# A change to a kernel

A Trainium2 kernel in raw Bass. Each change is traced through the code before it is run; then its result is given, and at the end why.

## The inputs

From the reference program:

~~~python
D_MODEL = 1024
BATCH = 1
SEQ = 512
DEPTH = 2
HEAD_DIM = 64
ROPE_THETA = 10000.0
NORM_EPS = 1e-6
BLOCK = 128
NEG_INF = -1e30
A_Q_HEADS = 8
A_KV_HEADS = 2
A_HALF_WINDOW = 128
B_GROUPS = ((128, 1), (512, 4), (2048, 16))
B_HEADS_PER_GROUP = 4
MOE_GROUPS = 4
EXPERTS_PER_GROUP = 8
N_EXPERTS = MOE_GROUPS * EXPERTS_PER_GROUP
EXPERT_TOP_K = 2
D_EXPERT = 256
MOE_CHUNK = 1024
A_Q_DIM = A_Q_HEADS * HEAD_DIM
A_KV_DIM = A_KV_HEADS * HEAD_DIM
B_DIM = B_HEADS_PER_GROUP * HEAD_DIM
IN_SPLITS = [A_Q_DIM, A_KV_DIM, A_KV_DIM] + [B_DIM] * (3 * len(B_GROUPS)) + [D_MODEL, D_MODEL]
D_IN = sum(IN_SPLITS)
IN_OFFSETS = [int(v) for v in np.cumsum(IN_SPLITS)[:-1]]
kernel_name = 'hybrid_gqa_dilated_hmoe_encoder'
_drawn_inputs = setup_inputs
def setup_inputs(seed: int = 0) -> dict:
    key = jax.random.key(seed)
    ks = jax.random.split(key, 16)
    f32 = jnp.float32
    nrm = lambda k, shape, scale: jax.random.normal(k, shape, f32) * scale
    return {
        'x': jax.random.normal(ks[0], (BATCH, SEQ, D_MODEL), f32),
        'attn_norm_g': 1.0 + nrm(ks[1], (DEPTH, D_MODEL), 0.01),
        'w_in': nrm(ks[2], (DEPTH, D_MODEL, D_IN), D_MODEL ** -0.5),
        'a_sink': nrm(ks[3], (DEPTH, A_Q_HEADS), 0.5),
        'w_branch_a': nrm(ks[4], (DEPTH, A_Q_DIM, D_MODEL), A_Q_DIM ** -0.5),
        'w_branch_b': nrm(ks[5], (DEPTH, B_DIM, D_MODEL), B_DIM ** -0.5),
        'w_out': nrm(ks[6], (DEPTH, D_MODEL, D_MODEL), D_MODEL ** -0.5),
        'ffn_norm_g': 1.0 + nrm(ks[7], (DEPTH, D_MODEL), 0.01),
        'w_router_group': nrm(ks[8], (DEPTH, D_MODEL, MOE_GROUPS), D_MODEL ** -0.5),
        'b_router_group': nrm(ks[9], (DEPTH, MOE_GROUPS), 0.01),
        'w_router_expert': nrm(ks[10], (DEPTH, D_MODEL, N_EXPERTS), D_MODEL ** -0.5),
        'b_router_expert': nrm(ks[11], (DEPTH, N_EXPERTS), 0.01),
        'w_exp_gate': nrm(ks[12], (DEPTH, N_EXPERTS, D_MODEL, D_EXPERT), D_MODEL ** -0.5),
        'w_exp_up': nrm(ks[13], (DEPTH, N_EXPERTS, D_MODEL, D_EXPERT), D_MODEL ** -0.5),
        'w_exp_down': nrm(ks[14], (DEPTH, N_EXPERTS, D_EXPERT, D_MODEL), D_EXPERT ** -0.5),
        'final_norm_g': 1.0 + nrm(ks[15], (D_MODEL,), 0.01),
    }
def setup_inputs(seed=0):
    import zlib
    import numpy as np
    out = dict(_drawn_inputs(seed))
    spreads = {}
    factors = {'attn_norm_g': 3.298,
     'a_sink': 64.0,
     'b_router_expert': 2.694,
     'final_norm_g': 32.805,
     'b_router_group': 6.032}
    for name, (base, spread) in spreads.items():
        noise = np.random.default_rng([zlib.crc32(name.encode()), seed]).standard_normal(out[name].shape)
        drawn = base * np.exp(spread * noise) if base else spread * noise
        out[name] = __import__('jax').numpy.asarray(drawn.astype(out[name].dtype))
    for name, factor in factors.items():
        out[name] = (out[name] * factor).astype(out[name].dtype)
    return out
~~~

## The kernel

This version passes the check below. Parts that the changes do not touch are left out, as marked.

~~~python
import math
from contextlib import ExitStack
import concourse.bass as bass
from concourse import mybir
FP32 = mybir.dt.float32
F32R = mybir.dt.float32r
BF16 = mybir.dt.bfloat16
I32 = mybir.dt.int32
U32 = mybir.dt.uint32
ALU = mybir.AluOpType
ACT = mybir.ActivationFunctionType
AX = mybir.AxisListType
P = 128
T = 512
TT = T // P
D = 1024
KD = D // P
DH = 64
EPS = 1e-6
SCALE = DH ** -0.5
NE = 32
NGRP = 4
EPG = NE // NGRP
# ... lines 24 to 32 stand in the diff
BLOCK_B = [(V, 0), (V, 1), (V, 2), (R, 0), (R, 1), (R, 2), (R, 3), (R, 4), (R, 5)]
BLOCKS = [BLOCK_A, BLOCK_B, BLOCK_B]
QKV = [(b, kind, idx) for b, blk in enumerate(BLOCKS) for kind, idx in blk]
NQ = len(QKV)
NGATE = 3 * KD
NOUT = 8
NT = NQ + NGATE + NOUT
# ... lines 40 to 43 left out
NSTEP_A, NSTEP_B = 16, 4
# ... lines 45 to 47 left out
    order, turned = [], [0]
# ... lines 49 to 54 left out
    order += [("turn", waiting.pop()), ("tile", nxt)]
# ... lines 56 to 60 left out
        last = nxt
# ... lines 62 to 75 left out
ORDER = attention_order()
K_ORDER = [6, 7, 0, 1, 2, 3, 4, 5]
C_COS, C_SIN, C_ID, C_TRI, C_ONE, C_IOTA = 0, 512, 1024, 1152, 1280, 1408
C_TOK = C_IOTA + CAP
C_THR = C_TOK + 8
C_END = C_THR + 8
MA, MB = 3 * P, T + 2 * P
# ... lines 83 to 88 stand in the diff
        return -(-n // 32) * 32
    KB = 1024
    base = after(nc.sbuf_base)
    R_X, R_C, R_W, R_H, R_Q, R_S = (base + n * KB for n in (0, 16, 31, 79, 135, 183))
# ... lines 93 to 101 left out
    g_col = par[:, KD * NLOG + NLOG:KD * NLOG + NLOG + KD]
# ... lines 103 to 114 stand in the diff
    o_lo = at("o_lo", R_H + 44 * KB, [6, T], F32R)
    qk_a = at("qk_a", R_Q, [5, T], FP32)
# ... lines 117 to 125 left out
    m_hi = at("m_hi", R_Q, [KD, T], F32R)
    m_lo = at("m_lo", R_Q + 16 * KB, [KD, T], F32R)
# ... lines 128 to 150 stand in the diff
        return cst[:, a:a + n]
    ident = c(C_ID, P)
    _w = [0]
    def word(n, *shape):
        a = _w[0]
        _w[0] += n
        v = rt[:, a:a + n]
        if len(shape) == 2:
            v = v.rearrange("p (a b) -> p a b", b=shape[1])
        if len(shape) == 3:
# ... lines 161 to 167 stand in the diff
    top_g = word(TT * 8, TT, 8)
    idx_g = word(TT * 8, TT, 8)
# ... lines 170 to 177 left out
    oh8 = word(TT * 2 * EPG, TT, 2, EPG)
# ... lines 179 to 191 stand in the diff
    nm2 = small[:, 32:36]
    rsum = small[:, 36:40]
# ... lines 194 to 196 left out
    with ctx:
        bank = [ctx.enter_context(nc.psum_tensor(f"bank{i}", [P, T], FP32)) for i in range(8)]
        def sem(name):
            return ctx.enter_context(nc.semaphore(name))
        def sems(*names):
            return [sem(n) for n in names]
        cst_ld, par_ld, gr_ld = sems("cst_ld", "par_ld", "gr_ld")
        x_ld = sems(*(f"x_ld{t}" for t in range(TT)))
        raw_ld = sems("raw_ld0", "raw_ld1")
        hi_ok, lo_ok, w_used = sems("hi_ok", "lo_ok", "w_used")
        x_ok, sq_ok, ms_ok, rt_ok, rs_ok, xn_ok, xt_ok = sems("x_ok", "sq_ok", "ms_ok", "rt_ok", "rs_ok", "xn_ok", "xt_ok")
        hhi_ok, hlo_ok = sems("hhi_ok", "hlo_ok")
        pj_act, pj_dve, sn_ok, rope_ok, vt_ok, v_ok = sems("pj_act", "pj_dve", "sn_ok", "rope_ok", "vt_ok", "v_ok")
        sw_ld = sems("sw_ld0", "sw_ld1")
        sc_ok, mx_ok, ex_ok, pr_ok, tr_ok = sems("sc_ok", "mx_ok", "ex_ok", "pr_ok", "tr_ok")
        pta_ok, ptd_ok, pv_ok, ohi_ok, olo_ok = sems("pta_ok", "ptd_ok", "pv_ok", "ohi_ok", "olo_ok")
# ... lines 213 to 236 stand in the diff
                (("sp", nc.sync), ("act", nc.scalar), ("pe", nc.tensor), ("dve", nc.vector), ("pool", nc.gpsimd))}
# ... lines 238 to 242 left out
        def hold(eng, s, value):
            eng.wait_ge(s, value)
            eng.sem_inc(held[eng.engine], 1)
# ... lines 246 to 254 left out
        def _(sp):
            for t in range(TT):
                sp.dma_start(x[:, t, :], x_in[t * P:(t + 1) * P, :]).then_inc(x_ld[t], 16)
            def load_tile(l, i):
                if i >= 2:
                    need(sp, hi_ok, l * NT + i - 1)
                    need(sp, lo_ok, l * NT + i - 1)
                else:
# ... lines 263 to 282 stand in the diff
                    return
                r = ROPES[i]
                hold(sp, pj_act, l * NQ + i + 1)
                if r >= 2:
                    sp.wait_ge(rope_ok, l * ROPES[NQ] + r - 1)
                for q in range(4):
                    sp.dma_start(swp[q * 32:q * 32 + 32, r % 2, :], pj[(q ^ 1) * 32:(q ^ 1) * 32 + 32, r % 2, :]).then_inc(sw_ld[r % 2], 16)
            with sp.Fori(0, L) as l:
                for i in range(NT):
                    if 4 <= i < NQ + 4:
                        swap_halves(l, i - 4)
                    load_tile(l, i)
# ... lines 295 to 312 stand in the diff
                    sp.dma_start(dn[0][:, :, :, :].rearrange("p e k n -> p e (k n)"),
# ... lines 314 to 321 stand in the diff
                        sp.dma_start(yld[:, k, t, :], y_rows[k * T + t * P:k * T + (t + 1) * P, :]).then_inc(yl_ld[k][t], 16)
            for t in range(TT):
                sp.wait_ge(fin_ok, t + 1)
                sp.dma_start(out[t * P:(t + 1) * P, :], yld[:, 1, t, :]).then_inc(out_st, 16)
            sp.wait_ge(out_st, TT * 16)
# ... lines 327 to 330 left out
        def _(pe):
# ... lines 332 to 340 left out
            def project(dst, i, k0=0, src=(h_hi, h_lo), kn=KD):
                for k in range(kn):
                    last = three(dst, wt(i, k0 + k), (src[0][:, k, :], src[1][:, k, :]), k == 0, k == kn - 1)
                return last
# ... lines 345 to 352 stand in the diff
                    pe.wait_ge(xn_ok, l * TT + t + 1)
# ... lines 354 to 528 left out
                pe.wait_ge(rk_ok, l + 1)
# ... lines 530 to 621 stand in the diff
                    down(0, ov_dn)
                    pe.wait_ge(ov_y, q + 1)
                overflow(pe, l, more_experts)
        @block.scalar
# ... lines 626 to 633 stand in the diff
                if i >= 2:
                    act.wait_ge(w_used, l * NT + it * 6 + i - 1)
                run(w_hi[i % 2][:, :], raw[:, i % 2, :], ACT.Copy).then_inc(hi_ok, 1)
            def square(t, l):
                act.wait_ge(x_ok, l * TT + t + 1)
# ... lines 639 to 654 left out
            with act.Fori(0, L) as l:
# ... lines 656 to 744 left out
                def copy_xtr(t, l=l):
                    act.wait_ge(xtr_ok, l * TT + t + 1)
                    run(xtr[:, 0:4, t * P:(t + 1) * P], bank[2 * (t % 2)][:, :].rearrange("p (k n) -> p k n", k=4),
                        ACT.Copy).then_inc(xtra_ok, 1)
# ... lines 749 to 751 left out
                for t in range(TT):
# ... lines 753 to 760 stand in the diff
                run(ge, ge, ACT.Exp).then_inc(ra_ok, 1)
# ... lines 762 to 798 stand in the diff
            square(TT - 1, L)
# ... lines 800 to 803 left out
        def _(dve):
            v = nc.vector
            tt, ts, stt = v.tensor_tensor, v.tensor_scalar, v.scalar_tensor_tensor
# ... lines 807 to 813 left out
            v.memset(rounds_i[0:1, :], 0)
# ... lines 815 to 821 stand in the diff
            def split_lo(l, i, it=0):
                need(dve, hi_ok, l * NT + it * 6 + i + 1)
                tt(w_lo[i % 2][:, :], raw[:, i % 2, :], w_hi[i % 2][:, :].bitcast(FP32), ALU.subtract).then_inc(lo_ok, 1)
            def mean(t, n):
                one = slice(t, t + 1)
                dve.wait_ge(sq_ok, n + 1)
                ts(ms[:, one], ss[:, one], 1.0 / D, EPS, ALU.mult, ALU.add).then_inc(ms_ok, 1)
            def rstd(one, n):
# ... lines 830 to 835 left out
                v.drain()
                ts(nt2[:, one], nt2[:, one], -0.5, 1.5, ALU.mult, ALU.add)
# ... lines 838 to 846 stand in the diff
                if t:
                    mean(t - 1, t - 1)
                    rstd(slice(t - 1, t), t - 1).then_inc(rs_ok, 1)
            masks_in()
            v.drain()
            with dve.Fori(0, L) as l:
# ... lines 853 to 963 left out
                for i in range(NQ + NGATE + 3, NT):
                    split_lo(l, i)
                    if i == NQ + NGATE + 5:
# ... lines 967 to 973 stand in the diff
                for t in range(TT):
# ... lines 975 to 1051 left out
                v.drain()
                ts(rankm, rankm, -NEVER, None, ALU.add)
# ... lines 1054 to 1104 stand in the diff
                v.drain()
                v.tensor_copy(rounds_i[0:1, bass.ds(2 * l, 2)], rounds_f[0:1, :])
                v.drain()
# ... lines 1108 to 1160 stand in the diff
            rstd(slice(TT - 1, TT), 2 * L * TT + TT - 1).then_inc(rs_ok, 1)
# ... lines 1162 to 1164 left out
        def _(pool):
# ... lines 1166 to 1170 left out
            with pool.Fori(0, L) as l:
# ... lines 1172 to 1188 left out
                with pool.Fori(0, KD // 2) as it:
                    for half in range(2):
                        n = l * KD + it * 2 + half
                        need(pool, br_ok, n + 2)
                        g.tensor_tensor(mab[:, half, 0, :], mab[:, half, 0, :], mab[:, half, 1, :], ALU.add).then_inc(sum_ok, 1)
                        pool.wait_ge(mhi_ok, n + 1)
                        g.tensor_tensor(m_lo[:, bass.ds(it * 2 + half, 1), :].rearrange("p o n -> p (o n)"), mab[:, half, 0, :],
# ... lines 1196 to 1220 stand in the diff
    cos, sin = np.cos(ang).T.astype(np.float32), np.sin(ang).T.astype(np.float32)
# ... lines 1222 to 1225 left out
    k[:, C_TRI:C_TRI + P] = np.triu(np.ones((P, P)), 1)
# ... lines 1227 to 1234 stand in the diff
    ma = np.where(np.abs(np.arange(-P, 2 * P)[None, :] - q) <= 128, 0.0, off)
# ... lines 1236 to 1241 left out
def lay_out(np, w):
    w_in, L = w["w_in"], w["w_in"].shape[0]
# ... lines 1244 to 1248 left out
    for i, (b, kind, idx) in enumerate(QKV):
# ... lines 1250 to 1273 left out
    def up(a):
        return a.reshape(L, NE, KD, P, FE).transpose(0, 1, 3, 2, 4)
    gu_w = np.concatenate([up(w["w_exp_gate"]), up(w["w_exp_up"])], axis=-1).reshape(L * PAIRS, 2, P, KD * 2 * FE)
    dn_w = w["w_exp_down"].reshape(L, NE, 2, P, D).transpose(0, 1, 3, 2, 4).reshape(L * PAIRS, 2, P, 2 * D)
# ... lines 1278 to 1282 left out
    order = [h for j in range(4) for h in (j, j + 4)]
# ... lines 1284 to 1291 stand in the diff
    import concourse.bacc as bacc
# ... lines 1293 to 1302 left out
~~~

## The check

Each version is built for the chip and then run in the instruction-level simulator with its race detector on. The run must end, and the outputs must be finite and agree with the reference within bounds. A version can fail by a data race, a semaphore race, a deadlock, NaN or inf, wrong values, a read of memory that it has not written, or a refusal by the build. The simulator fills memory that was never written with NaN and refuses most reads of bytes that still belong to an earlier tile.

## Change 1, to the kernel above

~~~diff
--- before.py
+++ after.py
@@ -24,9 +24,10 @@
 FE = 256
 CAP = 64
 PAIRS = NE // 2
-BIG = 4096.0
 NEVER = 1000.0
 NLOG = NGRP + NE
+RING = 3
+MORE_AT = {s: sum(1 for n in range(2, PAIRS) if n % RING == s) for s in range(RING)}
 PARAMS = KD * NLOG + NLOG + 2 * KD + 8
 V, R = "v", "rope"
 BLOCK_A = [(V, 0), (R, 4), (R, 0), (R, 1), (R, 2), (R, 3)]
@@ -83,6 +84,7 @@
 def hybrid_encoder(nc, x_in, stream, gu_w, dn_w, params, g_rows, consts, masks, out):
     L = stream.shape[0]
     y_rows = nc.dram_tensor("y_rows", (2 * T, D), FP32, kind="Internal").ap()
+    h2_rows = nc.dram_tensor("h2_rows", (T, D), FP32, kind="Internal").ap()
     def at(name, offset, shape, dt):
         return nc.alloc_sbuf_tensor_at(name, [P, *shape], dt, offset=offset)
     def after(n):
@@ -103,12 +105,15 @@
     g2_col = par[:, KD * NLOG + NLOG + KD:KD * NLOG + NLOG + 2 * KD]
     sink = par[:, PARAMS - 8:PARAMS]
     nsink = at("nsink", o, [8], FP32); o = after(o + 32)
+    info = at("info", o, [TT, 2, NE], F32R); o = after(o + 4 * TT * 2 * NE)
+    idx_y = at("idx_y", o, [PAIRS], I32); o = after(o + 4 * PAIRS)
+    idx_h = at("idx_h", o, [PAIRS], I32); o = after(o + 4 * PAIRS)
     small = at("small", o, [288], FP32); o = after(o + 4 * 288)
     gl8 = small[:, 96:128].rearrange("p (t n) -> p t n", n=8)
     cum = small[:, 128:288].rearrange("p (t n) -> p t n", n=NE)
-    assert o <= R_W, o
-    gu = [at("gu0", R_W, [2, KD, 2 * FE], FP32), at("gu1", R_H, [2, KD, 2 * FE], FP32)]
-    dn = [at("dn0", R_W + 32 * KB, [2, 2, D], FP32), at("dn1", R_H + 32 * KB, [2, 2, D], FP32)]
+    assert o <= R_C + 15 * KB - 64, o
+    gu = [at(f"gu{i}", r, [2, KD, 2 * FE], FP32) for i, r in enumerate((R_W, R_H, R_Q))]
+    dn = [at(f"dn{i}", r + 32 * KB, [2, 2, D], FP32) for i, r in enumerate((R_W, R_H, R_Q))]
     h_hi = at("h_hi", R_H, [KD, T], F32R)
     h_lo = at("h_lo", R_H + 16 * KB, [KD, T], F32R)
     o_hi = at("o_hi", R_H + 32 * KB, [6, T], F32R)
@@ -128,23 +133,21 @@
     sg = at("sg", R_Q + 32 * KB, [2, 2, T], FP32)
     mab = at("mab", R_Q + 40 * KB, [2, 2, T], FP32)
     xn = at("xn", R_Q, [TT, D], FP32)
-    h2_hi = at("h2_hi", R_Q, [TT, D], F32R)
-    h2_lo = at("h2_lo", R_Q + 16 * KB, [TT, D], F32R)
-    yb = at("yb", R_Q + 32 * KB, [2, D], FP32)
-    xn2 = yb
-    junk = at("junk", R_Q + 44 * KB, [2, D], BF16)
     g_row = at("g_row", R_Q + 40 * KB, [D], FP32)
-    sel = at("sel", R_Q + 40 * KB, [2, TT, P], F32R)
-    z = at("z", R_Q + 44 * KB, [FE], FP32)
-    zt = at("zt", R_Q + 45 * KB, [2, P], FP32)
-    sil = at("sil", R_Q + 46 * KB, [FE], FP32)
     yld = at("yld", R_Q, [2, TT, D], FP32)
     raw = at("raw", R_S, [2, 1024], FP32)
     w_hi = [at(f"w_hi{i}", R_S + (8 + 8 * i) * KB, [1024], F32R) for i in range(2)]
     w_lo = [at(f"w_lo{i}", R_S + (12 + 8 * i) * KB, [1024], F32R) for i in range(2)]
     xtr = at("xtr", R_S + 8 * KB, [KD, T], FP32)
     xg = at("xg", R_S + 8 * KB, [D], FP32)
-    xgt = at("xgt", R_S + 12 * KB, [KD, P], FP32)
+    yb = at("yb", R_S + 12 * KB, [D], FP32)
+    xgt = at("xgt", R_H + 48 * KB, [2, KD, P], FP32)
+    xn2 = [at(f"xn2_{t}", R_H + 48 * KB + 4 * KB * t, [D], FP32) for t in range(2)] + [at("xn2_2", R_S, [D], FP32)]
+    z = at("z", R_S, [FE], FP32)
+    zt = at("zt", R_S + 1 * KB, [2, P], FP32)
+    sil = at("sil", R_S + 2 * KB, [FE], FP32)
+    junk = at("junk", R_S + 4 * KB, [2, D], BF16)
+    sel = at("sel", R_S + 4 * KB, [2, TT, P], F32R)
     rt = at("rt", R_S + 16 * KB, [2048], FP32)
     mask_f32 = at("mask_f32", R_W, [MA + TT * T + 2 * P], FP32)
     def c(a, n):
@@ -161,7 +164,7 @@
             v = v.rearrange("p (a b c) -> p a b c", b=shape[1], c=shape[2])
         return v
     rankm = word(TT * NE, TT, NE)
-    info = word(TT * 2 * NE, TT, 2, NE)
+    wts = word(TT * 8, TT, 8)
     elog = word(TT * NE, TT, NE)
     lgt = word(T)
     lsc = word(TT * NLOG, TT, NLOG)
@@ -179,13 +182,10 @@
     asg = word(TT * NE, TT, NE)
     rtmp = elog
     ge = word(TT * NGRP, TT, NGRP)
-    wts = word(TT * 8, TT, 8)
     assert _w[0] <= 2048, _w[0]
     more = small[:, 40:48]
     rounds_f = small[:, 48:50]
     rounds_i = at("rounds_i", R_C + 15 * KB - 64, [2 * 4], I32)
-    idx_row = at("idx_row", R_C + 15 * KB - 32, [2], I32)
-    wslot = small[:, 52:54]
     ss, ms, rs = small[:, 0:4], small[:, 4:8], small[:, 8:12]
     nt1, nt2 = small[:, 12:16], small[:, 16:20]
     nmx, den, es = small[:, 20:24], small[:, 24:28], small[:, 28:32]
@@ -213,24 +213,21 @@
         sig_ok, br_ok, sum_ok, mhi_ok, mlo_ok = sems("sig_ok", "br_ok", "sum_ok", "mhi_ok", "mlo_ok")
         om_ok, xo_ok = sems("om_ok", "xo_ok")
         xtr_ok, xtra_ok, xtrd_ok = sems("xtr_ok", "xtra_ok", "xtrd_ok")
-        h2_ok, h2hi_ok, h2lo_ok = sems("h2_ok", "h2hi_ok", "h2lo_ok")
+        h2_ok, h2_st0, h2_st = sems("h2_ok", "h2_st0", "h2_st")
         lgt_ok, lgs_ok, lg_ok, rd_ok, ra_ok, rk_ok, lgd_ok, route_ok = sems(
             "lgt_ok", "lgs_ok", "lg_ok", "rd_ok", "ra_ok", "rk_ok", "lgd_ok", "route_ok")
-        piece_ld = sem("piece_ld")
-        gu_ld, dn_ld = sems("gu_ld0", "gu_ld1"), sems("dn_ld0", "dn_ld1")
-        sel_ok, ga_ok, xga_ok, xgd_ok, xgt_ok, xta_ok, xtd_ok = sems(
-            "sel_ok", "ga_ok", "xga_ok", "xgd_ok", "xgt_ok", "xta_ok", "xtd_ok")
+        first_gu, first_dn = sems("first_gu0", "first_gu1"), sems("first_dn0", "first_dn1")
+        gu_ld, dn_ld = sems(*(f"gu_ld{i}" for i in range(RING))), sems(*(f"dn_ld{i}" for i in range(RING)))
+        sel_ok, inf_ok, ix_ok, xg_ld, xgt_ok, xtd_ok = sems("sel_ok", "inf_ok", "ix_ok", "xg_ld", "xgt_ok", "xtd_ok")
         gu_ok, sil_ok, z_ok, zt_ok, zte_ok, dn_ok, ya_ok, yd_ok = sems(
             "gu_ok", "sil_ok", "z_ok", "zt_ok", "zte_ok", "dn_ok", "ya_ok", "yd_ok")
-        inf_ok, ix_ok = sems("inf_ok", "ix_ok")
-        ysc = sems("ysc0", "ysc1")
+        ysc = sem("ysc")
         yl_ld = [sems(*(f"yl_ld{k}_{t}" for t in range(TT))) for k in range(2)]
         fin_ok, out_st = sems("fin_ok", "out_st")
-        ov_ld, ov_sel, ov_inf, ov_ga, ov_xg, ov_xt, ov_xe, ov_gu, ov_sil, ov_z, ov_zt, ov_ze, ov_dn, ov_y, ov_sc = sems(
-            *("ov_" + n for n in ("ld", "sel", "inf", "ga", "xg", "xt", "xe", "gu", "sil", "z", "zt", "ze", "dn", "y", "sc")))
-        ahead = {hi_ok: 1, lo_ok: 1, dn_ok: 1, z_ok: 1, ya_ok: 1, yd_ok: 1, sig_ok: 1, br_ok: 1, mlo_ok: 1, pv_ok: 1,
-                 mx_ok: 1, ysc[0]: 16, ysc[1]: 16, ov_sc: 16}
-        MASK_PARTS = ((ysc[0], 0, MA), (ysc[1], MA, MA + 2 * T), (ov_sc, MA + 2 * T, MA + TT * T + 2 * P))
+        ov_ld, ov_sel, ov_inf, ov_ix, ov_ga, ov_xt, ov_xe, ov_gu, ov_sil, ov_z, ov_zt, ov_ze, ov_dn, ov_y, ov_sc = sems(
+            *("ov_" + n for n in ("ld", "sel", "inf", "ix", "ga", "xt", "xe", "gu", "sil", "z", "zt", "ze", "dn", "y", "sc")))
+        ahead = {hi_ok: 1, lo_ok: 1, sig_ok: 1, br_ok: 1, mlo_ok: 1, pv_ok: 1, mx_ok: 1, ysc: 16, xg_ld: 16, ov_sc: 16}
+        MASK_PARTS = ((ysc, 0, MA), (xg_ld, MA, MA + 2 * T), (ov_sc, MA + 2 * T, MA + TT * T + 2 * P))
         def need(eng, s, value):
             eng.wait_ge(s, value + ahead[s])
         held = {e.engine: sem(f"held_{n}") for n, e in
@@ -263,20 +260,23 @@
                     need(sp, hi_ok, l * NT)
                     need(sp, lo_ok, l * NT)
                 sp.dma_start(raw[:, i % 2, :], stream[bass.ds(l, 1), i, :, :].rearrange("o p n -> p (o n)")).then_inc(raw_ld[i % 2], 16)
-            def load_gu(l, p, s):
+            def load_gu(l, p):
+                s = p % RING
                 sp.dma_start(gu[s][:, :, :, :].rearrange("p e k n -> p e (k n)"),
                              gu_w[bass.ds(l * PAIRS + p, 1), :, :, :].rearrange("o e p n -> p (o e) n")).then_inc(gu_ld[s], 16)
-            def load_dn(l, p, s):
+            def load_dn(l, p):
+                s = p % RING
                 sp.dma_start(dn[s][:, :, :, :].rearrange("p e k n -> p e (k n)"),
                              dn_w[bass.ds(l * PAIRS + p, 1), :, :, :].rearrange("o e p n -> p (o e) n")).then_inc(dn_ld[s], 16)
-            def load_piece(l, n):
+            def load_piece(l, p, n):
                 if n < 8:
                     e, k = divmod(n, 4)
-                    dst, src = gu[0][:, e, 2 * k:2 * k + 2, :].rearrange("p k n -> p (k n)"), gu_w[bass.ds(l * PAIRS, 1), e, :, k * D:(k + 1) * D]
+                    dst, src = gu[p][:, e, 2 * k:2 * k + 2, :].rearrange("p k n -> p (k n)"), gu_w[bass.ds(l * PAIRS + p, 1), e, :, k * D:(k + 1) * D]
+                    done = first_gu[p]
                 else:
                     e, f = divmod(n - 8, 2)
-                    dst, src = dn[0][:, e, f, :], dn_w[bass.ds(l * PAIRS, 1), e, :, f * D:(f + 1) * D]
-                done = {7: gu_ld[0], 11: dn_ld[0]}.get(n, piece_ld)
+                    dst, src = dn[p][:, e, f, :], dn_w[bass.ds(l * PAIRS + p, 1), e, :, f * D:(f + 1) * D]
+                    done = first_dn[p]
                 sp.dma_start(dst, src.rearrange("o p n -> p (o n)")).then_inc(done, 16)
             def swap_halves(l, i):
                 if QKV[i][1] == V:
@@ -295,18 +295,22 @@
                     if i == NQ + 3:
                         need(sp, pv_ok, (l + 1) * STEPS)
                     if NQ + 3 <= i < NQ + 3 + 12:
-                        load_piece(l, i - NQ - 3)
-                sp.wait_ge(w_used, l * NT + NQ + NGATE)
-                load_gu(l, 1, 1)
-                load_dn(l, 1, 1)
-                with sp.Fori(1, PAIRS // 2) as it:
-                    for s in range(2):
-                        sp.wait_ge(gu_ok, l * PAIRS + 2 * it + s - 1)
-                        load_gu(l, 2 * it + s, s)
-                        need(sp, dn_ok, l * PAIRS + 2 * it + s - 1)
-                        load_dn(l, 2 * it + s, s)
+                        load_piece(l, 0, i - NQ - 3)
+                    if i == NQ + NGATE + 2:
+                        sp.wait_ge(w_used, l * NT + NQ + NGATE)
+                    if NQ + NGATE + 2 <= i < NQ + NGATE + 6:
+                        for n in range(3):
+                            load_piece(l, 1, 3 * (i - NQ - NGATE - 2) + n)
+                sp.wait_ge(w_used, (l + 1) * NT)
+                for p in range(2, PAIRS):
+                    if p >= RING:
+                        sp.wait_ge(gu_ok, l * PAIRS + p - RING + 1)
+                    load_gu(l, p)
+                    if p >= RING:
+                        sp.wait_ge(dn_ok, l * PAIRS + p - RING + 1)
+                    load_dn(l, p)
                 def more_experts(r, p, q):
-                    need(sp, dn_ok, (l + 1) * PAIRS)
+                    sp.wait_ge(dn_ok, (l + 1) * PAIRS)
                     need(sp, ov_sc, q * 16)
                     sp.dma_start(gu[0][:, :, :, :].rearrange("p e k n -> p e (k n)"),
                                  gu_w[bass.ds(l * PAIRS + p, 1), :, :, :].rearrange("o e p n -> p (o e) n")).then_inc(ov_ld, 16)
@@ -314,8 +318,7 @@
                                  dn_w[bass.ds(l * PAIRS + p, 1), :, :, :].rearrange("o e p n -> p (o e) n")).then_inc(ov_ld, 16)
                 overflow(sp, l, more_experts)
                 total = sp.value_load(rounds_i[0:1, bass.ds(2 * l + 3, 1)], min_val=0, max_val=7 * PAIRS * 2)
-                for s in range(2):
-                    need(sp, ysc[s], (l + 1) * PAIRS * 8)
+                need(sp, ysc, (l + 1) * PAIRS * 16)
                 need(sp, ov_sc, total * 16)
                 for t in range(TT):
                     for k in range(2):
@@ -345,8 +348,7 @@
             def keep_busy(dst, times):
                 for _ in range(times):
                     mm(dst, ident, c(C_COS, dst.shape[-1]), start=True, stop=True)
-            for s in (dn_ok, pv_ok):
-                pe.sem_inc(s, ahead[s])
+            pe.sem_inc(pv_ok, ahead[pv_ok])
             pe.wait_ge(cst_ld, 16)
             with pe.Fori(0, L) as l:
                 for t in range(TT):
@@ -530,92 +532,84 @@
                 mm(bank[6][:, 0:(TT + 1) * NE], c(C_ONE, P), cum[:, :, :], start=True, stop=False)
                 mm(bank[6][:, 0:TT * NE], c(C_TRI, P), asg[:, :, :], start=False, stop=True).then_inc(lgd_ok, 1)
                 keep_busy(bank[7][:, :], 2)
-                def gather(s, e0, info_done, done):
-                    read_info(s, e0, info_done)
-                    gather_rows(s, done)
-                def read_info(s, e0, info_done):
+                def read_info(s, e0, done):
                     for t in range(TT):
-                        last = mm(bank[5][:, 2 * P:2 * P + 4], sel[:, s, t, :].bitcast(FP32), info[:, t, :, bass.ds(e0, 2)],
+                        last = mm(bank[6][:, 2 * P:2 * P + 4], sel[:, s, t, :], info[:, t, :, bass.ds(e0, 2)],
                                   start=t == 0, stop=t == TT - 1)
-                    last.then_inc(info_done, 1)
-                def gather_rows(s, done):
-                    for t in range(TT):
-                        for half in range(2):
-                            for n, part in enumerate((h2_hi, h2_lo)):
-                                last = mm(bank[half][:, :], sel[:, s, t, :], part[:, t, half * T:(half + 1) * T],
-                                          start=t == 0 and n == 0, stop=t == TT - 1 and n == 1)
                     last.then_inc(done, 1)
                 def turn(done):
                     for k in range(KD):
                         last = nc.tensor.transpose(bank[2 + k // 4][:, (k % 4) * P:(k % 4 + 1) * P], xg[:, k * P:(k + 1) * P], ident)
                     last.then_inc(done, 1)
-                def up(s, done):
+                def up(b, x_s, w_s, done):
                     for k in range(KD):
                         for e in range(2):
-                            last = mm(bank[4][e * CAP:(e + 1) * CAP, :], xgt[:, k, e * CAP:(e + 1) * CAP], gu[s][:, e, k, :],
+                            last = mm(bank[b][e * CAP:(e + 1) * CAP, :], xgt[:, x_s, k, e * CAP:(e + 1) * CAP], gu[w_s][:, e, k, :],
                                       start=k == 0, stop=k == KD - 1)
                     last.then_inc(done, 1)
                 def turn_z(done):
                     for f in range(2):
-                        last = nc.tensor.transpose(bank[5][:, f * P:(f + 1) * P], z[:, f * P:(f + 1) * P], ident)
+                        last = nc.tensor.transpose(bank[6][:, f * P:(f + 1) * P], z[:, f * P:(f + 1) * P], ident)
                     last.then_inc(done, 1)
-                def down(s, done):
+                def down(w_s, done):
                     for half in range(2):
                         for f in range(2):
                             for e in range(2):
-                                last = mm(bank[6 + half][e * CAP:(e + 1) * CAP, :], zt[:, f, e * CAP:(e + 1) * CAP],
-                                          dn[s][:, e, f, half * T:(half + 1) * T], start=f == 0, stop=f == 1)
+                                last = mm(bank[4 + half][e * CAP:(e + 1) * CAP, :], zt[:, f, e * CAP:(e + 1) * CAP],
+                                          dn[w_s][:, e, f, half * T:(half + 1) * T], start=f == 0, stop=f == 1)
                     last.then_inc(done, 1)
                 n0 = l * PAIRS
-                pe.wait_ge(piece_ld, (l + 1) * 10 * 16)
-                pe.wait_ge(sel_ok, n0 + 1)
-                pe.wait_ge(h2lo_ok, l * TT + TT)
-                gather_rows(0, ga_ok)
+                def landed(first, later, n):
+                    if n < 2:
+                        pe.wait_ge(first[n], (l + 1) * (8 if first is first_gu else 4) * 16)
+                    else:
+                        nth = sum(1 for p in range(2, n) if p % RING == n % RING)
+                        pe.wait_ge(later[n % RING], (l * MORE_AT[n % RING] + nth + 1) * 16)
+                def where(n):
+                    pe.wait_ge(sel_ok, n0 + n + 1)
+                    if n:
+                        pe.wait_ge(ix_ok, n0 + n)
+                    read_info(n % 2, 2 * n, inf_ok)
+                def rows_in(n):
+                    need(pe, xg_ld, (n0 + n + 1) * 16)
+                    if n:
+                        pe.wait_ge(xtd_ok, n0 + n)
+                    turn(xgt_ok)
+                def down_pair(n):
+                    pe.wait_ge(zte_ok, n0 + n + 1)
+                    landed(first_dn, dn_ld, n)
+                    if n:
+                        pe.wait_ge(ya_ok, n0 + n)
+                        pe.wait_ge(yd_ok, n0 + n)
+                    down(n % RING, dn_ok)
                 pe.wait_ge(route_ok, l + 1)
-                read_info(0, 0, inf_ok)
-                keep_busy(bank[7][:, :], 1)
-                pe.wait_ge(xga_ok, n0 + 1)
-                pe.wait_ge(xgd_ok, n0 + 1)
-                turn(xgt_ok)
-                keep_busy(bank[7][:, :], 1)
-                def pair(it, s, last_pair=False):
-                    n = n0 + 2 * it + s
-                    pe.wait_ge(xta_ok, n + 1)
-                    pe.wait_ge(xtd_ok, n + 1)
-                    pe.wait_ge(gu_ld[s], (l * (PAIRS // 2) + it + 1) * 16)
-                    need(pe, z_ok, n)
-                    up(s, gu_ok)
-                    if not last_pair:
-                        pe.wait_ge(sel_ok, n + 2)
-                        gather(1 - s, 2 * (2 * it + s + 1), inf_ok, ga_ok)
-                    need(pe, z_ok, n + 1)
-                    if not last_pair:
-                        pe.wait_ge(ix_ok, n + 2)
+                where(0)
+                where(1)
+                keep_busy(bank[7][:, :], 4)
+                rows_in(0)
+                for n in range(PAIRS):
+                    pe.wait_ge(xtd_ok, n0 + n + 1)
+                    landed(first_gu, gu_ld, n)
+                    up(n % 2, n % 2, n % RING, gu_ok)
+                    if n + 1 < PAIRS:
+                        rows_in(n + 1)
+                    if n:
+                        down_pair(n - 1)
+                    pe.wait_ge(z_ok, n0 + n + 1)
                     turn_z(zt_ok)
-                    if not last_pair:
-                        pe.wait_ge(xga_ok, n + 2)
-                        pe.wait_ge(xgd_ok, n + 2)
-                        turn(xgt_ok)
-                    pe.wait_ge(zte_ok, n + 1)
-                    pe.wait_ge(dn_ld[s], (l * (PAIRS // 2) + it + 1) * 16)
-                    need(pe, ya_ok, n)
-                    need(pe, yd_ok, n)
-                    down(s, dn_ok)
-                with pe.Fori(0, PAIRS // 2 - 1) as it:
-                    pair(it, 0)
-                    pair(it, 1)
-                pair(PAIRS // 2 - 1, 0)
-                pair(PAIRS // 2 - 1, 1, True)
+                    if n + 2 < PAIRS:
+                        where(n + 2)
+                down_pair(PAIRS - 1)
                 def more_experts(r, p, q):
-                    need(pe, ya_ok, n0 + PAIRS)
-                    need(pe, yd_ok, n0 + PAIRS)
+                    pe.wait_ge(ya_ok, n0 + PAIRS)
+                    pe.wait_ge(yd_ok, n0 + PAIRS)
                     pe.wait_ge(ov_sel, q + 1)
-                    gather(0, 2 * p, ov_inf, ov_ga)
-                    pe.wait_ge(ov_xg, q + 1)
+                    read_info(0, 2 * p, ov_inf)
+                    pe.wait_ge(ov_ga, (q + 1) * 16)
                     turn(ov_xt)
                     pe.wait_ge(ov_xe, q + 1)
                     pe.wait_ge(ov_ld, (q + 1) * 32)
-                    up(0, ov_gu)
+                    up(0, 0, 0, ov_gu)
                     pe.wait_ge(ov_z, q + 1)
                     turn_z(ov_zt)
                     pe.wait_ge(ov_ze, q + 1)
@@ -626,8 +620,7 @@
         def _(act):
             run = nc.scalar.activation
             act.dma_start(cst[:, :], consts).then_inc(cst_ld, 16)
-            for s in (hi_ok, ya_ok):
-                act.sem_inc(s, ahead[s])
+            act.sem_inc(hi_ok, ahead[hi_ok])
             act.sem_inc(sig_ok, ahead[sig_ok] + 2)
             def split_hi(l, i, it=0):
                 act.wait_ge(raw_ld[i % 2], (l * (NT // 2) + it * 3 + i // 2 + 1) * 16)
@@ -753,8 +746,6 @@
                     if t == TT - 1:
                         act.wait_ge(lgt_ok, l + 1)
                         run(lgt[0:NLOG, :], bank[4][0:NLOG, :], ACT.Copy).then_inc(lgs_ok, 1)
-                    act.wait_ge(h2_ok, l * TT + t + 1)
-                    run(h2_hi[:, t, :], xn2[:, t % 2, :], ACT.Copy).then_inc(h2hi_ok, 1)
                     if t + 2 < TT:
                         copy_xtr(t + 2)
                 act.wait_ge(rd_ok, 2 * l + 1)
@@ -762,37 +753,21 @@
                 act.wait_ge(rd_ok, 2 * l + 2)
                 run(wts[:, :, 3:4], wts[:, :, 2:3], ACT.Exp).then_inc(ra_ok, 1)
                 n0 = l * PAIRS
-                def first_half(n):
-                    act.wait_ge(ga_ok, n + 1)
-                    run(xg[:, 0:T], bank[0][:, :], ACT.Copy).then_inc(xga_ok, 1)
-                def turned(n):
-                    act.wait_ge(xgt_ok, n + 1)
-                    run(xgt[:, 0:4, :], bank[2][:, :].rearrange("p (k n) -> p k n", k=4), ACT.Copy).then_inc(xta_ok, 1)
-                def pair(it, s, last_pair=False):
-                    n = n0 + 2 * it + s
-                    act.wait_ge(gu_ok, n + 1)
-                    run(sil[:, :], bank[4][:, 0:FE], ACT.Silu).then_inc(sil_ok, 1)
-                    if not last_pair:
-                        first_half(n + 1)
-                    act.wait_ge(zt_ok, n + 1)
-                    need(act, dn_ok, n)
-                    run(zt[:, :, :], bank[5][:, 0:FE].rearrange("p (f n) -> p f n", f=2), ACT.Copy).then_inc(zte_ok, 1)
-                    if not last_pair:
-                        turned(n + 1)
-                    need(act, dn_ok, n + 1)
-                    act.wait_ge(ix_ok, n + 1)
-                    need(act, ysc[s], (l * (PAIRS // 2) + it) * 16)
-                    run(yb[:, s, 0:T], bank[6][:, :], ACT.Identity, scale=wslot[:, s:s + 1]).then_inc(ya_ok, 1)
-                first_half(n0)
-                turned(n0)
-                with act.Fori(0, PAIRS // 2 - 1) as it:
-                    pair(it, 0)
-                    pair(it, 1)
-                pair(PAIRS // 2 - 1, 0)
-                pair(PAIRS // 2 - 1, 1, True)
+                def y_half(n):
+                    act.wait_ge(dn_ok, n0 + n + 1)
+                    need(act, ysc, (n0 + n) * 16)
+                    run(yb[:, 0:T], bank[4][:, :], ACT.Copy).then_inc(ya_ok, 1)
+                for n in range(PAIRS):
+                    act.wait_ge(gu_ok, n0 + n + 1)
+                    run(sil[:, :], bank[n % 2][:, 0:FE], ACT.Silu).then_inc(sil_ok, 1)
+                    if n:
+                        y_half(n - 1)
+                    act.wait_ge(zt_ok, n0 + n + 1)
+                    run(zt[:, :, :], bank[6][:, 0:FE].rearrange("p (f n) -> p f n", f=2), ACT.Copy).then_inc(zte_ok, 1)
+                y_half(PAIRS - 1)
                 def more_experts(r, p, q):
                     act.wait_ge(ov_gu, q + 1)
-                    run(sil[:, :], bank[4][:, 0:FE], ACT.Silu).then_inc(ov_sil, 1)
+                    run(sil[:, :], bank[0][:, 0:FE], ACT.Silu).then_inc(ov_sil, 1)
                 overflow(act, l, more_experts)
                 load_table()
                 norm(l + 1)
@@ -815,7 +790,8 @@
             v.memset(gl8, -3.0e38)
             v.memset(cum[:, 0:1, :], 0.0)
             v.memset(rounds_f[:, :], 0.0)
-            for s in (lo_ok, z_ok, yd_ok, mx_ok):
+            ts(info[:, :, 1, :], c(C_TOK + TT, TT).rearrange("p (t o) -> p t o", o=1).to_broadcast([P, TT, NE]), 0.0, None, ALU.add)
+            for s in (lo_ok, mx_ok):
                 dve.sem_inc(s, ahead[s])
             dve.sem_inc(br_ok, ahead[br_ok] + 1)
             v.drain()
@@ -838,9 +814,9 @@
                 v.drain()
                 return tt(rs[:, one], nt1[:, one], nt2[:, one], ALU.mult)
             def h2_tile(t, l):
-                if t >= 2:
-                    dve.wait_ge(h2lo_ok, l * TT + t - 1)
-                stt(xn2[:, t % 2, :], x[:, t, :], rs[:, t:t + 1], g_row[:, :], ALU.mult, ALU.mult).then_inc(h2_ok, 1)
+                if t == 3:
+                    dve.wait_ge(h2_st0, (l + 1) * 16)
+                ts(xn2[t % 3][:, :], x[:, t, :], rs[:, t:t + 1], None, ALU.mult).then_inc(h2_ok, 1)
             for t in range(TT):
                 dve.wait_ge(x_ld[t], 16)
                 dve.sem_inc(x_ok, 1)
@@ -967,7 +943,6 @@
                         dve.wait_ge(w_used, l * NT + NQ + NGATE + 4)
                         for t in range(TT):
                             tt(x[:, t, 0:T], x[:, t, 0:T], bank[t][:, :], ALU.add).then_inc(xo_ok, 1)
-                dve.wait_ge(gr_ld, (l + 1) * 16)
                 def copy_xtr(t, l=l):
                     dve.wait_ge(xtr_ok, l * TT + t + 1)
                     v.tensor_copy(xtr[:, 4:8, t * P:(t + 1) * P], bank[2 * (t % 2) + 1][:, :].rearrange("p (k n) -> p k n", k=4)).then_inc(xtrd_ok, 1)
@@ -1054,51 +1029,32 @@
                 tt(wts[:, :, 7:8], wts[:, :, 6:7], wts[:, :, 3:4], ALU.mult)
                 v.drain()
                 n0 = l * PAIRS
-                def choose(s, e0, done, shift=None):
+                def choose(s, e0, done):
                     src = rankm[:, :, bass.ds(e0, 2)]
                     for t in range(TT):
                         last = tt(sel[:, s, t, :].rearrange("p (e n) -> p e n", e=2),
                                   c(C_IOTA, CAP).rearrange("p (o n) -> p o n", o=1).to_broadcast([P, 2, CAP]),
                                   src[:, t, :].rearrange("p (e o) -> p e o", o=1).to_broadcast([P, 2, CAP]), ALU.is_equal)
                     last.then_inc(done, 1)
-                def slots(s):
-                    at0 = 2 * P
+                def slots(n, done):
                     for e in range(2):
-                        rows = slice(e * CAP, (e + 1) * CAP)
-                        v.tensor_copy(wslot[rows, s:s + 1], bank[5][rows, at0 + e:at0 + e + 1])
-                        last = ts(idx_row[rows, s:s + 1], bank[5][rows, at0 + 2 + e:at0 + 3 + e], BIG, None, ALU.add)
-                    return last
-                def second_half(n, s):
-                    dve.wait_ge(ga_ok, n + 1)
-                    v.tensor_copy(xg[:, T:D], bank[1][:, :]).then_inc(xgd_ok, 1)
-                def turned(n):
-                    dve.wait_ge(xgt_ok, n + 1)
-                    v.tensor_copy(xgt[:, 4:8, :], bank[3][:, :].rearrange("p (k n) -> p k n", k=4)).then_inc(xtd_ok, 1)
-                def pair(it, s, left=2):
-                    n = n0 + 2 * it + s
-                    dve.wait_ge(sil_ok, n + 1)
-                    tt(z[:, :], bank[4][:, FE:2 * FE], sil[:, :], ALU.mult).then_inc(z_ok, 1)
-                    if left >= 1:
-                        dve.wait_ge(inf_ok, n + 2)
-                        need(dve, ysc[1 - s], (l * (PAIRS // 2) + it + s) * 16)
-                        slots(1 - s).then_inc(ix_ok, 1)
-                        second_half(n + 1, 1 - s)
-                        turned(n + 1)
-                    if left >= 2:
-                        choose(s, 2 * (2 * it + s + 2), sel_ok)
-                    need(dve, dn_ok, n + 1)
-                    need(dve, ysc[s], (l * (PAIRS // 2) + it) * 16)
-                    ts(yb[:, s, T:D], bank[7][:, :], wslot[:, s:s + 1], None, ALU.mult).then_inc(yd_ok, 1)
+                        rows, at0 = slice(e * CAP, (e + 1) * CAP), 2 * P + e
+                        ts(idx_h[rows, n:n + 1], bank[6][rows, at0 + 2:at0 + 3], float(T), None, ALU.add)
+                        last = ts(idx_y[rows, n:n + 1], bank[6][rows, at0:at0 + 1], float(2 * T), None, ALU.add)
+                    last.then_inc(done, 1)
+                def turned(s, done):
+                    for kh in range(2):
+                        k4 = slice(4 * kh, 4 * kh + 4)
+                        last = tt(xgt[:, s, k4, :], bank[2 + kh][:, :].rearrange("p (k n) -> p k n", k=4),
+                                  g2_col[:, k4].rearrange("p (k o) -> p k o", o=1).to_broadcast([P, 4, P]), ALU.mult)
+                    last.then_inc(done, 1)
+                def y_half(n):
+                    dve.wait_ge(dn_ok, n0 + n + 1)
+                    need(dve, ysc, (n0 + n) * 16)
+                    v.tensor_copy(yb[:, T:D], bank[5][:, :]).then_inc(yd_ok, 1)
                 choose(0, 0, sel_ok)
                 choose(1, 2, sel_ok)
-                tok = c(C_TOK, 8)
-                for which, (a1, a2) in enumerate(((wts[:, :, 6:7], wts[:, :, 7:8]),
-                                                  (tok[:, 0:TT].rearrange("p (t o) -> p t o", o=1), tok[:, TT:2 * TT].rearrange("p (t o) -> p t o", o=1)))):
-                    tt(info[:, :, which, :], one, a1.to_broadcast([P, TT, NE]), ALU.mult)
-                    tt(rtmp, two_, a2.to_broadcast([P, TT, NE]), ALU.mult)
-                    v.drain()
-                    tt(info[:, :, which, :], info[:, :, which, :], rtmp, ALU.add)
-                    v.drain()
+                stt(info[:, :, 0, :], two_, float(T), c(C_TOK, TT).rearrange("p (t o) -> p t o", o=1).to_broadcast([P, TT, NE]), ALU.mult, ALU.add)
                 ts(more[:, 0:7], c(C_THR, 7), cnt_s[:, 0:1], None, ALU.is_lt)
                 v.drain()
                 v.tensor_reduce(rounds_f[:, 0:1], more[:, 0:7], AX.X, ALU.add)
@@ -1108,53 +1064,58 @@
                 stt(rounds_f[:, 1:2], rounds_f[:, 0:1], float(PAIRS), rounds_f[:, 1:2], ALU.mult, ALU.add)
                 v.drain()
                 v.tensor_copy(rounds_i[0:1, bass.ds(2 * l + 3, 1)], rounds_f[0:1, 1:2]).then_inc(route_ok, 1)
-                dve.wait_ge(inf_ok, n0 + 1)
-                slots(0).then_inc(ix_ok, 1)
-                second_half(n0, 0)
-                turned(n0)
-                with dve.Fori(0, PAIRS // 2 - 1) as it:
-                    pair(it, 0)
-                    pair(it, 1)
-                pair(PAIRS // 2 - 1, 0, 1)
-                pair(PAIRS // 2 - 1, 1, 0)
+                for n in range(2):
+                    dve.wait_ge(inf_ok, n0 + n + 1)
+                    slots(n, ix_ok)
+                dve.wait_ge(xgt_ok, n0 + 1)
+                turned(0, xtd_ok)
+                for n in range(PAIRS):
+                    if n + 2 < PAIRS:
+                        choose(n % 2, 2 * (n + 2), sel_ok)
+                    dve.wait_ge(sil_ok, n0 + n + 1)
+                    tt(z[:, :], bank[n % 2][:, FE:2 * FE], sil[:, :], ALU.mult).then_inc(z_ok, 1)
+                    if n + 1 < PAIRS:
+                        dve.wait_ge(xgt_ok, n0 + n + 2)
+                        turned((n + 1) % 2, xtd_ok)
+                    if n:
+                        y_half(n - 1)
+                    if n + 2 < PAIRS:
+                        dve.wait_ge(inf_ok, n0 + n + 3)
+                        slots(n + 2, ix_ok)
+                y_half(PAIRS - 1)
                 def more_experts(r, p, q):
                     with dve.If(p == 0):
                         ts(rankm, rankm, -float(CAP), None, ALU.add)
                         v.drain()
-                    need(dve, ysc[0], (l + 1) * (PAIRS // 2) * 16)
-                    need(dve, ysc[1], (l + 1) * (PAIRS // 2) * 16)
+                    need(dve, ysc, (l + 1) * PAIRS * 16)
                     need(dve, ov_sc, q * 16)
                     choose(0, 2 * p, ov_sel)
-                    dve.wait_ge(ov_ga, q + 1)
-                    v.tensor_copy(xg[:, 0:T], bank[0][:, :])
-                    slots(0)
-                    v.tensor_copy(xg[:, T:D], bank[1][:, :]).then_inc(ov_xg, 1)
+                    dve.wait_ge(ov_inf, q + 1)
+                    slots(0, ov_ix)
                     dve.wait_ge(ov_xt, q + 1)
-                    for kh in range(2):
-                        last = v.tensor_copy(xgt[:, 4 * kh:4 * kh + 4, :], bank[2 + kh][:, :].rearrange("p (k n) -> p k n", k=4))
-                    last.then_inc(ov_xe, 1)
+                    turned(0, ov_xe)
                     dve.wait_ge(ov_sil, q + 1)
-                    tt(z[:, :], bank[4][:, FE:2 * FE], sil[:, :], ALU.mult).then_inc(ov_z, 1)
+                    tt(z[:, :], bank[0][:, FE:2 * FE], sil[:, :], ALU.mult).then_inc(ov_z, 1)
                     dve.wait_ge(ov_zt, q + 1)
-                    v.tensor_copy(zt[:, :, :], bank[5][:, 0:FE].rearrange("p (f n) -> p f n", f=2)).then_inc(ov_ze, 1)
+                    v.tensor_copy(zt[:, :, :], bank[6][:, 0:FE].rearrange("p (f n) -> p f n", f=2)).then_inc(ov_ze, 1)
                     dve.wait_ge(ov_dn, q + 1)
-                    ts(yb[:, 0, 0:T], bank[6][:, :], wslot[:, 0:1], None, ALU.mult)
-                    ts(yb[:, 0, T:D], bank[7][:, :], wslot[:, 0:1], None, ALU.mult).then_inc(ov_y, 1)
+                    v.tensor_copy(yb[:, 0:T], bank[4][:, :])
+                    v.tensor_copy(yb[:, T:D], bank[5][:, :]).then_inc(ov_y, 1)
                 overflow(dve, l, more_experts)
                 for t in range(TT):
                     dve.wait_ge(yl_ld[0][t], (l + 1) * 16)
-                    tt(x[:, t, :], x[:, t, :], yld[:, 0, t, :], ALU.add)
+                    stt(x[:, t, :], yld[:, 0, t, :], wts[:, t, 6:7], x[:, t, :], ALU.mult, ALU.add)
                     if t:
                         mean(t - 1, (2 * l + 2) * TT + t - 1)
                     v.drain()
                     dve.wait_ge(yl_ld[1][t], (l + 1) * 16)
-                    tt(x[:, t, :], x[:, t, :], yld[:, 1, t, :], ALU.add).then_inc(x_ok, 1)
+                    stt(x[:, t, :], yld[:, 1, t, :], wts[:, t, 7:8], x[:, t, :], ALU.mult, ALU.add).then_inc(x_ok, 1)
                     if t:
                         rstd(slice(t - 1, t), (2 * l + 2) * TT + t - 1).then_inc(rs_ok, 1)
             def final(t):
                 dve.wait_ge(xn_ok, L * TT + t + 1)
                 tt(yld[:, 1, t, :], xn[:, t, :], g_row[:, :], ALU.mult).then_inc(fin_ok, 1)
-            dve.wait_ge(gr_ld, (L + 1) * 16)
+            dve.wait_ge(gr_ld, 16)
             final(0)
             mean(TT - 1, 2 * L * TT + TT - 1)
             final(1)
@@ -1196,25 +1157,40 @@
                                         m_hi[:, bass.ds(it * 2 + half, 1), :].bitcast(FP32).rearrange("p o n -> p (o n)"),
                                         ALU.subtract).then_inc(mlo_ok, 1)
                 need(pool, mlo_ok, l * KD + KD + 1)
-                pool.dma_start(g_row[:, :], g_rows[bass.ds(l, 1), :, :].rearrange("o p n -> p (o n)")).then_inc(gr_ld, 16)
-                for t in range(TT):
-                    pool.wait_ge(h2hi_ok, l * TT + t + 1)
-                    g.tensor_tensor(h2_lo[:, t, :], xn2[:, t % 2, :], h2_hi[:, t, :].bitcast(FP32), ALU.subtract).then_inc(h2lo_ok, 1)
-                def scatter(s, done):
-                    pool.indirect_dma_start(out=y_rows[:, :], out_offset=bass.IndirectOffsetOnAxis(ap=idx_row[:, s:s + 1].bitcast(U32), axis=0),
-                                            in_=yb[:, s, :], in_offset=None, bounds_check=2 * T - 1, oob_is_err=False).then_inc(done, 16)
-                with pool.Fori(0, PAIRS // 2) as it:
-                    for s in range(2):
-                        n = l * PAIRS + it * 2 + s
-                        need(pool, ya_ok, n + 1)
-                        hold(pool, yd_ok, n + 1 + ahead[yd_ok])
-                        scatter(s, ysc[s])
+                for t in range(TT):
+                    hold(pool, h2_ok, l * TT + t + 1)
+                    pool.dma_start(h2_rows[t * P:(t + 1) * P, :], xn2[t % 3][:, :]).then_inc(h2_st0 if t == 0 else h2_st, 16)
+                n0 = l * PAIRS
+                def gather(n, done):
+                    pool.indirect_dma_start(out=xg[:, :], out_offset=None, in_=h2_rows[:, :],
+                                            in_offset=bass.IndirectOffsetOnAxis(ap=idx_h[:, n:n + 1].bitcast(U32), axis=0),
+                                            bounds_check=T - 1, oob_is_err=False).then_inc(done, 16)
+                def scatter(n, done):
+                    pool.indirect_dma_start(out=y_rows[:, :], out_offset=bass.IndirectOffsetOnAxis(ap=idx_y[:, n:n + 1].bitcast(U32), axis=0),
+                                            in_=yb[:, :], in_offset=None, bounds_check=2 * T - 1, oob_is_err=False).then_inc(done, 16)
+                pool.wait_ge(h2_st0, (l + 1) * 16)
+                pool.wait_ge(h2_st, (l + 1) * 3 * 16)
+                for n in range(PAIRS):
+                    if n:
+                        pool.wait_ge(xgt_ok, n0 + n)
+                    hold(pool, ix_ok, n0 + n + 1)
+                    gather(n, xg_ld)
+                    if n >= 2:
+                        pool.wait_ge(ya_ok, n0 + n - 1)
+                        hold(pool, yd_ok, n0 + n - 1)
+                        scatter(n - 2, ysc)
+                for n in range(PAIRS - 2, PAIRS):
+                    pool.wait_ge(ya_ok, n0 + n + 1)
+                    hold(pool, yd_ok, n0 + n + 1)
+                    scatter(n, ysc)
                 def more_experts(r, p, q):
+                    hold(pool, ov_ix, q + 1)
+                    gather(0, ov_ga)
                     hold(pool, ov_y, q + 1)
                     scatter(0, ov_sc)
                 overflow(pool, l, more_experts)
             pool.wait_ge(x_ok, L * TT + 1)
-            pool.dma_start(g_row[:, :], g_rows[L, :, :]).then_inc(gr_ld, 16)
+            pool.dma_start(g_row[:, :], g_rows).then_inc(gr_ld, 16)
 def constants(np):
     inv = (1.0 / (np.float32(10000.0) ** (np.arange(0, DH, 2, dtype=np.float32) / np.float32(DH)))).astype(np.float32)
     ang = (np.arange(T, dtype=np.float32)[:, None] * inv[None, :]).astype(np.float32)
@@ -1227,8 +1203,8 @@
     k[:, C_ONE:C_ONE + P] = 1.0
     k[:, C_IOTA:C_IOTA + CAP] = np.arange(CAP)
     tok = np.arange(T).reshape(TT, P).T
-    k[:, C_TOK:C_TOK + TT] = tok - BIG
-    k[:, C_TOK + TT:C_TOK + 2 * TT] = tok + T - BIG
+    k[:, C_TOK:C_TOK + TT] = tok - 2 * T
+    k[:, C_TOK + TT:C_TOK + 2 * TT] = tok - T
     k[:, C_THR:C_THR + 7] = CAP * np.arange(1, 8)
     q = np.arange(P)[:, None]
     off = -1e30
@@ -1284,8 +1260,7 @@
     sink = np.broadcast_to(w["a_sink"][:, None, order], (L, P, 8))
     g2_col = w["ffn_norm_g"].reshape(L, KD, P).transpose(0, 2, 1)
     params = np.concatenate([router, bias, g_col, g2_col, sink], axis=-1)
-    g_rows = np.concatenate([w["ffn_norm_g"], w["final_norm_g"][None]])
-    g_rows = np.broadcast_to(g_rows[:, None, :], (L + 1, P, D))
+    g_rows = np.broadcast_to(w["final_norm_g"][None, :], (P, D))
     return [np.ascontiguousarray(a) for a in (w["x"].reshape(T, D), stream, gu_w, dn_w, params, g_rows)]
 def kernel(**inputs):
     import numpy as np
~~~

### Trace

1. Hunks in order.
- Constants: `RING = 3`, `MORE_AT`; `BIG` goes. New DRAM `h2_rows`.
- R_C gains `info` (F32R), `idx_y`, `idx_h`; third slot `gu2`/`dn2` at R_Q.
- `yb`, `xgt`, `xn2`, `z`, `zt`, `sil`, `junk`, `sel` move to R_S or R_H+48 KB; `wts` moves inside `rt`; `idx_row`, `wslot` go.
- Semaphores: `h2_st0`, `h2_st`, `first_gu`, `first_dn`, `xg_ld`, `ov_ix`, one `ysc`; `ahead` shrinks.
- SP: pairs 0 and 1 in pieces, pairs 2..15 through the ring.
- PE: `read_info` and `turn_z` in bank 6, `up` in bank n%2, `down` in banks 4/5, new loop.
- ACT: `h2_hi` and `xg` copies go; silu, `y_half`, `zt` copy.
- DVE: `info` fill, `h2_tile`, `slots`, `turned`, `y_half`, weighting by `wts` at the end.
- Pool: `h2_rows` stores, gather, scatter. Host constants and `g_rows`.

2. Space. R_C grows by 1024 + 64 + 64 = 1152 bytes; the lines that form `o` before `nsink` are left out, so the assert cannot be summed. `gu2` + `dn2` take 32 + 16 KB, R_Q+0..48 KB, ending exactly at R_S (183 − 135 = 48).

3. Ring counts. Pairs 2..15 give slot 0: 3, 6, 9, 12, 15; slot 1: 4, 7, 10, 13; slot 2: 2, 5, 8, 11, 14, so `MORE_AT` = {5, 4, 5}. `landed` for n=2 waits `gu_ld[2]` ≥ 16, n=5 ≥ 32, n=15 `gu_ld[0]` ≥ 80; layer 1, n=2 waits (5+0+1)·16 = 96. `first_gu` takes 8 pieces (128), `first_dn` 4 (64), each waited in full. Load p=3 waits `gu_ok` ≥ 1, the `up` of pair 0 in the same slot, so only one DMA per ring semaphore is in flight. Pair 2 lands on `m_hi`/`m_lo` behind `sp.wait_ge(w_used, (l + 1) * NT)`. The counts agree.

4. Indices. `info[:,:,0]` = two_·512 + tok − 1024, `info[:,:,1]` = tok − 512. A filled slot gives `idx_y` = tok or tok+512 and `idx_h` = tok. An empty slot sums to 0, giving 1024 and 512, above `bounds_check` 1023 and 511, so it is skipped. Whether a float32r moving operand of four columns is legal, the Trainium skill does not say.

5. Can the pipeline stall? Pool trip n: gather(n) needs `xgt_ok` ≥ n and `ix_ok` ≥ n+1. `slots(0)`, `slots(1)` precede the DVE loop, `slots(n+2)` ends trip n. scatter(n−2) needs `y_half(n-2)`, run in trip n−1 after `turned(n)`, which needs gather(n), already issued. `y_half(m)` needs `ysc` ≥ 16m + 16 ahead, i.e. scatter(m−1), issued one trip before. Last trip: `down_pair(15)` waits `ya_ok` ≥ 15; `y_half(15)` needs scatter(14), the first of the tail loop. `h2_tile(3)` waits `h2_st0`, issued after `h2_ok` ≥ 1. No cycle forms.

6. Bank 6, PE against ACT. In PE trip n: `turn_z(zt_ok)` writes `bank[6][:, 0:256]`, then `where(n + 2)` writes `bank[6][:, 256:260]`. ACT: `act.wait_ge(zt_ok, n0 + n + 1)`, then the copy of `bank[6][:, 0:FE]` with `.then_inc(zte_ok, 1)`. Does `where` wait for that copy? Its waits are `sel_ok` ≥ n+3 and `ix_ok` ≥ n+2. For n=0: `sel_ok` = 3 comes from `choose` at the head of DVE trip 0, `ix_ok` = 2 from `slots(1)` before the loop; both precede `z_ok` = 1, which PE has already passed. So the four `read_info` matmuls start straight after `zt_ok` rises, as ACT is released to read the same bank on all 128 partitions. `zte_ok` ≥ 1 is first waited in `down_pair(0)`, in trip 1. The old order put `read_info` after a `down` that had waited `zte_ok`; that order is gone. The Trainium skill, "PSUM — Partial Sum Buffer", states that two engines on one bank and quadrant collide even at disjoint columns. The pair is unordered in trips 0 to 13 of each layer: a bank conflict.

7. Bank 6, DVE against ACT. `slots(n + 2, ix_ok)` reads columns 256..259 after `inf_ok` ≥ n+3. Just before it `y_half(n - 1)` waits `dn_ok` ≥ n, which implies only `zte_ok` ≥ n, the copy of pair n−1. The copy of pair n stays unordered with these reads, and the same page counts read against read as a collision. `turn_z(n)` against `slots(n+1)` is covered only by `z_ok`, raised by a later DVE instruction.

8. Other banks. `up(n+2)` rewrites bank n%2 after `z_ok` ≥ n+1, which follows `sil_ok`. `turn` rewrites banks 2/3 behind `xtd_ok`. `down` waits `ya_ok` and `yd_ok`; ACT reads bank 4 and DVE bank 5. ACT's write of `zt` for pair n follows `zt_ok`, raised after `down(n-1)`; the Trainium skill, "TensorE: Matmul & The Clock Gate", gives matmuls completion in program order. These close.

9. `junk` now lies at R_S+4..8 KB, which is `raw[:, 1, :]` (`raw` is [2, 1024] fp32 at R_S). `load_tile(0, 1)` waits only `hi_ok`, `lo_ok` ≥ 0 + 1, met by the opening `sem_inc`s, so that DMA has no printed order against `square`. The lines that write `junk` are left out; if `square` writes it, a write-write race arises at the start of layer 0. It remains a suspicion only.

10. Other aliases. `xn2[2]` covers `z`, `zt`, `sil`, and `xn2[0:2]` covers `xgt`; `pool.wait_ge(h2_st0…)` and `pool.wait_ge(h2_st, (l + 1) * 3 * 16)` precede gather(0), from which those writes descend. `sel` at +4 KB is clear of `xn2[2]` at +0..4 KB. `dn1` ends at R_H+48 KB, where `xn2[0]` begins.

11. `xg` under its own name. The gather skips empty slots (1024 assignments over 2048 slots), yet `turn` reads all 128 partitions. Those bytes were last written as `xtr`; a refused read is possible at `rows_in(0)`, slightly before step 6. The values are finite and their rows are skipped at the scatter.

12. `wts` (words 128..159 of `rt`, inside `w_hi[1]`) is now read by the closing `stt`s. The position of the next layer's `split_hi(l, 1)` relative to `square` of tile 3 is left out, so this stays open. Removing `wait_ge(gr_ld…)` matches the removed `g_row` read; the single final load gives the 16 waited.

13. Weighing. The bank 6 conflict of steps 6 and 7 is fully printed and lacks an ordering wait on every schedule, from trip 0 of layer 0. The `junk`/`raw` overlap would come earlier and is of the same class. The stale `xg` read and a build refusal of the F32R `info` matmul or the assert are possible but not shown. The forecast is a data race.

Verdict before the run: it fails with a data race (chance of passing: 7 in 100).

### Result

The version failed with a data race.

~~~text
PsumBankConflict: PSUM bank conflict (core 0): Activation READ(bank6) and the earlier PE WRITE(bank6) both use PSUM bank 6, partitions 0-31, and nothing orders them: the earlier instruction is PE instruction #1938 and engine Activation is only synchronized with PE instructions through #1934.
Prior Instruction I-3510 :  PE Matmult out=[dt.float32@bank6_set+256:[[512, 128], [1, 4]]] in=[dt.float32r@info_56_set+196:[[256, 128], [32, 2], [1, 2]], dt.float32r@sel_105_set+384:[[1024, 128], [1, 128]]] start_tensor_calc=False stop_tensor_calc=True tile_size=(128, 128) tile_position=(0, 0)  update:S[inf_ok]++1
Current Instruction I-5353 : ACT Activation wait:S[zt_ok]>=R[Activation_tmp_5348] out=[dt.float32@zt_102_set:[[256, 128], [1, 256]]] in=[dt.float32@bank6_set:[[512, 128], [1, 256]], 0, 1, 0] func=ActivationFunctionType.Copy  update:S[zte_ok]++1
~~~

## Trying a fix

Steps 6 and 7 found this: PE #1938, the last `read_info` matmul of `where(n + 2)`, writes bank 6, while the Activation copy is ordered only through #1934, which raises `zt_ok`. `where(n + 2)` has to wait for pair n's `zte_ok`; `slots(n + 2)` then follows through `inf_ok`.

~~~diff
--- before.py
+++ after.py
@@ -599,4 +599,5 @@
                     turn_z(zt_ok)
                     if n + 2 < PAIRS:
+                        pe.wait_ge(zte_ok, n0 + n + 1)
                         where(n + 2)
                 down_pair(PAIRS - 1)
~~~

The wait puts ACT's copy before the PE write and before DVE's read of bank 6. It adds no cycle: ACT's copy needs `zt_ok`, already raised, and `y_half(n - 1)`, whose `down` and scatter precede it. The next `turn_z` still follows `slots` through `z_ok`. Left-out lines could hide a second fault at the layer change: `wts` inside `w_hi[1]`, or `junk` over `raw`. The run got past the start of layer 0, so a pass is likelier than not. Chance of passing: 73 in 100.

The patched version passed the check.

The patch cures the fault. The run bears out the PE wait; that `slots(n + 2)` now follows ACT's copy is read from the code, and nothing was run on a chip. The overlap given up shared bank 6 and was never allowed, though in PE's program order the wait also stands before the next `up`, which does not need it. The forecast's `junk` and `wts` risks were guesses at left-out lines.

## Why change 1 failed

Two engines must be ordered per PSUM bank and quadrant, even on disjoint columns; the rule comes from the Trainium skill, "PSUM — Partial Sum Buffer". The original kernel also shared one bank (5), but the previous pair's `pe.wait_ge(zte_ok, n + 1)` stood before each in-loop `read_info` after the first.

On a chip the result could be wrong: by that page an overlap raises `PSUM_COLLISION` and colliding reads mostly return wrong data (not run).

The trace in hindsight. Step 6 decided it, naming the reported pair and trip. Step 5 is off by one in "issued one trip before": `scatter(m-1)` is issued in Pool trip m+1, the same trip number in which `y_half(m)` runs; its finding of no cycle stands, since that scatter precedes `gather(m+2)` in Pool's order.

Step 7 is false in "covered only by `z_ok`": `rows_in(n + 1)` precedes `turn_z` in trip n and waits on `xg_ld` for `gather(n + 1)`, which holds on `ix_ok` ≥ n+2, raised by `slots(n + 1)`. Its second fault, `slots` against ACT's copy in bank 6, is unreported but follows from the code. The patched version closes it too, because `inf_ok` now rises after PE's wait on `zte_ok`.

Steps 2, 9 and 12 rested on left-out lines; step 11 guessed at the simulator. The patched version keeps those lines and passed, so the assert, the float32r matmul, `junk`/`raw`, stale `xg` and `wts` draw no objection from build or simulator.

To carry over. When two engines touch the same quadrant of one PSUM bank, even at different columns or both only reading, check that a wait, or a chain of waits through other engines, orders each such pair. Include a read that the previous PE instruction has just released.
